# A change to a kernel

A Trainium2 kernel in raw Bass. Each change is traced through the code before it is run; then its result is given, and at the end why.

## The inputs

From the reference program:

~~~python
D_MODEL = 1024
BATCH = 1
SEQ = 512
DEPTH = 1
SSM_HEADS = 16
SSM_HEAD_DIM = 64
SSM_WIDTH = SSM_HEADS * SSM_HEAD_DIM
SSM_GROUPS = 2
SSM_STATE = 128
CONV_WIDTH = 4
CHUNK = 128
CONV_DIM = SSM_WIDTH + 2 * SSM_GROUPS * SSM_STATE
ATT_HEADS = 16
ATT_HEAD_DIM = 64
ATT_WIDTH = ATT_HEADS * ATT_HEAD_DIM
Q_BLOCK = 128
MIX_WIDTH = SSM_WIDTH + ATT_WIDTH
D_FF = 4 * D_MODEL
SPLITS = [SSM_WIDTH,
          SSM_WIDTH + CONV_DIM,
          SSM_WIDTH + CONV_DIM + SSM_HEADS,
          SSM_WIDTH + CONV_DIM + SSM_HEADS + ATT_WIDTH,
          SSM_WIDTH + CONV_DIM + SSM_HEADS + 2 * ATT_WIDTH,
          SSM_WIDTH + CONV_DIM + SSM_HEADS + 3 * ATT_WIDTH]
IN_COLS = SPLITS[-1] + ATT_HEADS
DEEPNORM_ALPHA = (2.0 * DEPTH) ** 0.25
DEEPNORM_BETA = (8.0 * DEPTH) ** -0.25
LN_EPS = 1e-5
RMS_EPS = 1e-5
HEAD_DIM = 64
N_Q_HEADS = 8
N_KV_HEADS = 2
Q_REP = N_Q_HEADS // N_KV_HEADS
ATTN_WIDTH = N_Q_HEADS * HEAD_DIM
KV_WIDTH = N_KV_HEADS * HEAD_DIM
WINDOW = 128
def setup_inputs(seed=0):
    out = dict(first_inputs(seed))
    for name, value in second_inputs(seed + 1).items():
        if name != "x":
            out[name + "_2"] = value
    return out
def setup_inputs(seed=0):
    import zlib
    import numpy as np
    out = dict(_drawn_inputs(seed))
    spreads = {}
    factors = {'conv_b': 6.241,
     'ln1_b': 2.981,
     'ln2_b': 3.117,
     'b_in_2': 3.012,
     'sinks_2': 50.595,
     'ln_v_g_2': 5.92,
     'ln_v_b_2': 25.869,
     'b_spatial_2': 4.199,
     'b_router_2': 3.664,
     'b_gate_2': 8.0,
     'b_up_2': 8.0,
     'b_down_2': 6.376,
     'ln2_b_2': 2.851,
     'b_out_2': 2.905}
    for name, (base, spread) in spreads.items():
        noise = np.random.default_rng([zlib.crc32(name.encode()), seed]).standard_normal(out[name].shape)
        drawn = base * np.exp(spread * noise) if base else spread * noise
        out[name] = __import__('jax').numpy.asarray(drawn.astype(out[name].dtype))
    for name, factor in factors.items():
        out[name] = (out[name] * factor).astype(out[name].dtype)
    return out
~~~

## The kernel

This version passes the check below. Parts that the changes do not touch are left out, as marked.

~~~python
from contextlib import ExitStack
import concourse.bass as bass
from concourse import mybir
F32 = mybir.dt.float32
BF16 = mybir.dt.bfloat16
I32 = mybir.dt.int32
U32 = mybir.dt.uint32
ALU = mybir.AluOpType
ACT = mybir.ActivationFunctionType
AX_X = mybir.AxisListType.X
P = 128
D = 1024
S = 512
T = S // P
KB = D // P
HALF = 512
# ... lines 17 to 26 left out
C_Z, C_XBC, C_DT, C_Q, C_F = 0, 1024, 2560, 2576, 5648
# ... lines 28 to 30 left out
EXPERTS = 32
# ... lines 32 to 40 left out
SLOT = 4096
RING = 4
# ... lines 43 to 46 left out
def plan_weights(A):
    w_ada, w_in, w_out = A["w_ada"][0], A["w_in"][0], A["w_out"][0]
    plan = []
# ... lines 50 to 52 left out
    gates = 0
    for kind, n in cols:
        c0 = (C_XBC if kind == "xbc" else C_Z) + HALF * n
# ... lines 56 to 62 left out
    for q in range(4):
        plan.append((("out", q), D, [(0, SLOT, rows_of(w_out, q * HALF, 4, 0, D))]))
    for g, kind in ((g, kind) for g in range(FG) for kind in range(2)):
        for h in range(2 if kind == 0 else 0):
            plan.append((("up", g, h), HALF, [(0, SLOT, rows_of(A["w_ff_in"][0], 0, KB, g * D + h * HALF, HALF))]))
        for h in range(2 if kind == 1 else 0):
            plan.append((("down", g, h), D, [(0, SLOT, rows_of(A["w_ff_out"][0], g * D + h * HALF, 4, 0, D))]))
    w2 = A["w_in_2"][0]
    plan.append((("q2",), HALF, [(0, SLOT, rows_of(w2, 0, KB, 0, HALF))]))
    plan.append((("kv2",), 2 * P, [(0, KB * 2 * P, rows_of(w2, 0, KB, HALF, 2 * P))]))
    plan.append((("g2",), HALF, [(0, SLOT, rows_of(w2, 0, KB, 1280, HALF))]))
    plan.append((("u2",), HALF, [(0, SLOT, rows_of(w2, 0, KB, 768, HALF))]))
    for q in range(2):
        plan.append((("out2", q), D, [(0, SLOT, rows_of(A["w_out_2"][0], q * HALF, 4, 0, D))]))
    return plan
class Weights:
    def __init__(self, nc, ctx, A):
        self.plan = plan_weights(A)
        self.index = {c[0]: n for n, c in enumerate(self.plan)}
# ... lines 82 to 87 stand in the diff
            self.value.append(count[n % RING])
        self.final = count
    def view(self, key):
        n = self.index[key]
        row = self.plan[n][1]
        size = sum(x[1] for x in self.plan[n][2])
        at = (n % RING) * SLOT
        return self.ring[:, at:at + size].rearrange("p (k n) -> p k n", n=row)
# ... lines 96 to 106 stand in the diff
                sp.dma_start(dst, src).then_inc(self.landed[n % RING], 16)
    def upto(self, sp, stop):
        keys = [c[0] for c in self.plan[self.sent:stop]]
# ... lines 110 to 114 left out
    def step(ins):
        count[0] += 1
        ins.then_inc(sem, 1)
        eng.wait_ge(sem, count[0])
    return step
def bc_mid(ap, n):
    return ap.unsqueeze(1).to_broadcast([ap.shape[0], n, ap.shape[-1]])
def bc_last(ap, n):
    return ap.unsqueeze(2).to_broadcast([ap.shape[0], ap.shape[-1], n])
R_C, R_SSMW, R_ATTW, R_CB, R_CW = 0, 8, 16, 24, 36
R_SH1, R_SC1, R_SH2, R_SC2, R_B2 = 84, 92, 100, 108, 116
R_ALL = 121
def stage_prepare(nc, A, G):
    with ExitStack() as ctx:
        def sb(name, shape, dt=F32):
            return ctx.enter_context(nc.sbuf_tensor(name, shape, dt))
        sem = G.sem
# ... lines 132 to 134 left out
        mod_rows = sb("mod_rows", [P, HALF])
        mod_col = sb("mod_col", [P, 2 * KB])
        params_in, x_in, consts, ident_ok = sem("params_in"), sem("x_in"), sem("consts"), sem("ident_ok")
        pcol_t, pcol_ok, cact_ok = sem("pcol_t"), sem("pcol_ok"), sem("cact_ok")
        rows_ok, cols_done, mod_ok = sem("rows_ok"), sem("cols_done"), sem("mod_ok")
# ... lines 140 to 143 left out
        ps = G.ps
        b_ada = A["b_ada"][0].rearrange("(r n) -> r n", n=P)
        block = ctx.enter_context(nc.Block())
        @block.sync
        def _(sp):
            sp.dma_start(c_rows[:], A["c"].rearrange("a (r n) -> (a r) n", n=P)).then_inc(c_in, 16)
            G.W.upto(sp, RING)
            for t in range(T):
                sp.dma_start(x_tok[:, t, :], A["x"][0, t * P:(t + 1) * P, :]).then_inc(x_in, 16)
            G.W.upto(sp, RING + 4)
        @block.gpsimd
        def _(pool):
            nc.gpsimd.memset(G.ident[:], 0.0).then_inc(consts, 1)
            nc.gpsimd.memset(G.tri[:], 1.0).then_inc(consts, 1)
            nc.gpsimd.memset(G.strict[:], 1.0).then_inc(consts, 1)
            nc.gpsimd.memset(G.ones[:], 1.0).then_inc(consts, 1)
            nc.gpsimd.memset(G.late[:], 0.0).then_inc(consts, 1)
            nc.gpsimd.memset(G.ident_bf[:], 0.0).then_inc(consts, 1)
# ... lines 162 to 168 stand in the diff
            keep(G.ident, ALU.not_equal, 0, -1, 1, 1.0).then_inc(ident_ok, 1)
            keep(G.ident_bf, ALU.not_equal, 0, -1, 1, 1.0).then_inc(ident_ok, 1)
            keep(G.tri, ALU.is_ge, 0, 1, -1, 0.0).then_inc(ident_ok, 1)
            keep(G.strict, ALU.is_gt, 0, 1, -1, 0.0).then_inc(ident_ok, 1)
            keep(G.late, ALU.is_ge, 0, 1, -1, NEG).then_inc(ident_ok, 1)
# ... lines 174 to 180 stand in the diff
            pool.dma_start(G.w_dtf[:, :, 0:16], rows_of(wi, 0, KB, C_DT, 16)).then_inc(G.dtf_in, 16)
            pool.dma_start(G.w_dtf[:, :, 16:32], rows_of(wi, 0, KB, C_F, 16)).then_inc(G.dtf_in, 16)
            for n, name in enumerate(("dt_bias", "f_bias", "a_log")):
                pool.dma_start(G.head_rows[:, 16 * n:16 * n + 16],
                               A[name][0:1, :].to_broadcast([P, 16])).then_inc(G.dtf_in, 16)
        @block.scalar
        def _(act):
            parts = [
# ... lines 189 to 193 left out
                (R_SH1, b_ada[0:16, :]),
                (R_SH2, b_ada[24:40, :]),
# ... lines 196 to 204 left out
                act.dma_start(dsk2[:], A["d_skip"][0].rearrange("(j a) -> a j", a=2)).then_inc(params_in, 16)
            act.wait_ge(c_done, 1)
            nc.scalar.activation(G.c_act[:], ps[:, 3, 0:KB], ACT.Silu).then_inc(cact_ok, 1)
# ... lines 208 to 216 stand in the diff
                                     scale=mod_col[:, KB + k:KB + k + 1]).then_inc(h_odd_ok, 1)
        @block.tensor
        def _(pe):
            pe.wait_ge(c_in, 16)
            pe.wait_ge(ident_ok, 8)
            nc.tensor.transpose(ps[:, 3, 0:KB], c_rows[:], G.ident[0:KB, 0:KB]).then_inc(c_done, 1)
            def transpose_x(k):
                if k >= 4:
                    pe.wait_ge(h_odd_ok if k % 2 else h_ok, k // 2 - 1)
                for t in range(T):
                    m = nc.tensor.transpose(ps[:, 4 + k % 4, t * P:(t + 1) * P], x_tok[:, t, k * P:(k + 1) * P],
                                            G.ident[:])
                m.then_inc(xt_done, 1)
            pe.wait_ge(cact_ok, 1)
            for k in range(KB):
                G.W.wait(pe, ("ada1", k // 2))
                w = G.W.view(("ada1", k // 2))
                for j in range(4):
                    m = nc.tensor.matmul(ps[32 * j:32 * j + 1, 2, :], G.c_act[:, k:k + 1],
                                         w[:, k % 2, j * HALF:(j + 1) * HALF], start=(k == 0), stop=(k == KB - 1))
                if k % 2:
                    m.then_inc(G.W.used, 1)
                if k == 3:
                    pe.wait_ge(params_in, 16 * 11)
                    nc.tensor.transpose(ps[:, 0, 0:R_ALL], prow[:], G.ident[0:R_ALL, 0:R_ALL]).then_inc(pcol_t, 1)
                    nc.tensor.matmul(ps[:, 1, 0:KB], halves[:], dsk2[:], start=True, stop=True).then_inc(dsk_ok, 1)
# ... lines 243 to 252 stand in the diff
                transpose_x(k)
        @block.vector
        def _(dve):
# ... lines 256 to 270 stand in the diff
                                        mod_col[:, k:k + 1], ALU.mult, ALU.add).then_inc(h_ok, 1)
def stage_streams(nc, A, G):
    with ExitStack() as ctx:
        def sb(name, shape, dt=F32):
            return ctx.enter_context(nc.sbuf_tensor(name, shape, dt))
        sem = G.sem
        ps = G.ps
        PAD = CONV_W - 1
        raw = sb("conv_in", [P, 3, PAD + S])
        acc = sb("conv_acc", [P, 2, S])
# ... lines 281 to 284 left out
        lnu = sb("dtf_ln", [P, T, 32])
        r = sb("dtf_r", [P, T, 32])
        sign = sb("sign_row", [P, 32])
# ... lines 288 to 294 stand in the diff
        conv_step, rate_ok, av_ok, sums_done, sums_ok = (sem(x) for x in (
            "conv_step", "rate_ok", "av_ok", "sums_done", "sums_ok"))
# ... lines 297 to 303 stand in the diff
        def _(sp):
            G.W.upto(sp, G.W.index[("qkv", 0)] + RING)
            sp.wait_ge(rows_ok, 2)
            sp.dma_start(G.sums_dram[0:16, :], rows[0:16, :]).then_inc(G.sums_out, 16)
            sp.dma_start(G.sums_dram[16:32, :], rows[32:48, :]).then_inc(G.sums_out, 16)
        @block.gpsimd
        def _(pool):
            nc.gpsimd.memset(raw[:, :, 0:PAD], 0.0).then_inc(pads, 1)
# ... lines 312 to 330 stand in the diff
            nc.scalar.activation(mul[:, 0:16], G.head_rows[:, 32:48], ACT.Exp).then_inc(rate_ok, 1)
            act.wait_ge(mag_ok, 1)
            nc.scalar.activation(e[:], mag[:], ACT.Exp, scale=-1.0).then_inc(e_ok, 1)
            act.wait_ge(u_ok, 1)
            nc.scalar.activation(lnu[:], u[:], ACT.Ln).then_inc(ln_ok, 1)
            def silu_conv(n):
                act.wait_ge(conv_acc, n + 1)
                nc.scalar.activation(G.xbcT[:, n, :], acc[:, n % 2, :], ACT.Silu,
# ... lines 339 to 344 stand in the diff
                act.wait_ge(f_done, n + 1)
                if n < XB:
                    if n >= 3:
                        act.wait_ge(conv_acc, n - 2)
                    nc.scalar.copy(raw[:, n % 3, PAD:], ps[:, n % 4, :]).then_inc(f_read, 1)
                else:
                    nc.scalar.activation(G.mixT[:, n - XB, :], ps[:, n % 4, :], ACT.Silu).then_inc(f_read, 1)
                if 1 <= n <= XB:
                    silu_conv(n - 1)
        @block.tensor
# ... lines 355 to 382 stand in the diff
                    nc.tensor.matmul(ps[:, 6, 64 + 16 * t:80 + 16 * t], G.tri[:], G.av[:, t, 0:16], start=True, stop=True)
                    nc.tensor.matmul(ps[:, 6, 16 * t:16 * t + 16], G.ones[:], G.av[:, t, 0:16], start=True, stop=True)
                for t in range(T):
                    at = slice(t * P, (t + 1) * P)
                    nc.tensor.matmul(ps[0:16, 7, at], G.av[:, t, 0:16], G.tri[:], start=True, stop=True)
                    for b in range(t):
                        nc.tensor.matmul(ps[32:48, 7, at], G.av[:, b, 16:32], G.ones[:], start=(b == 0), stop=False)
                    m = nc.tensor.matmul(ps[32:48, 7, at], G.av[:, t, 16:32], G.tri[:], start=(t == 0), stop=True)
                m.then_inc(sums_done, 1)
            n = 0
            for c, key in enumerate([("xbc", 0), ("xbc", 1), ("xbc", 2), ("z", 0), ("z", 1)]):
                G.W.wait(pe, key)
                w = G.W.view(key)
                for b in range(4):
                    if n >= 4:
                        pe.wait_ge(f_read, n - 3)
                    for k in range(KB):
                        m = nc.tensor.matmul(ps[:, n % 4, :], w[:, k, b * P:(b + 1) * P], G.hT[:, k, :],
                                             start=(k == 0), stop=(k == KB - 1))
                    m.then_inc(f_done, 1)
# ... lines 403 to 423 stand in the diff
            dve.wait_ge(e_ok, 1)
            nc.vector.tensor_scalar(u[:], e[:], 1.0, None, ALU.add).then_inc(u_ok, 1)
            dve.wait_ge(u_ok, 1)
# ... lines 427 to 437 left out
            def sums():
                dve.wait_ge(sums_done, 1)
                nc.vector.tensor_copy(rows[0:16, :], ps[0:16, 7, :]).then_inc(rows_ok, 1)
                nc.vector.tensor_scalar(rows[32:48, :], ps[32:48, 7, :], -1.0, None, ALU.mult).then_inc(rows_ok, 1)
# ... lines 442 to 447 stand in the diff
                if n >= 2:
                    dve.wait_ge(acc_free, n - 1)
                w = G.pcol[:, R_CW:R_CW + CONV_W * XB].rearrange("p (w n) -> p w n", n=XB)
                a = acc[:, n % 2, :]
                cstep(nc.vector.tensor_scalar(a, raw[:, n % 3, 0:S], w[:, 0, n:n + 1], None, ALU.mult))
                for i in range(1, CONV_W):
# ... lines 454 to 470 stand in the diff
    STEPS = T * 2
    UNITS = T * 2
    FROM = [P * (b * T - b * (b - 1) // 2) for b in range(T)]
    with ExitStack() as ctx:
        def sb(name, shape, dt=F32):
            return ctx.enter_context(nc.sbuf_tensor(name, shape, dt))
        sem = G.sem
        ps = G.ps
        B_PROJ, B_LOG, B_TR, B_X, B_Y, B_PV = 0, 2, 4, 5, 6, 7
        qT = sb("qT", [P, 2, S])
        kT = sb("kT", [P, 2, S])
        vv = sb("v_tok", [P, 2, T, P])
        nb = sb("key_bias", [P, 2, S])
        lg = sb("probs", [P, 4, S])
# ... lines 485 to 502 left out
        def _(sp):
            sp.wait_ge(G.sums_out, 32)
            for j in range(PAIRS):
# ... lines 506 to 509 left out
                sp.dma_start(acsb[:], G.sums_dram[8 * g:8 * g + 8, c * P:(c + 1) * P].unsqueeze(0)
                             .to_broadcast([P, 8, P])).then_inc(acs_in, 16)
                if j:
                    sp.wait_ge(q["logits_read"], UNITS * j)
                sp.dma_start(nb[:], G.sums_dram[16 + 2 * j:18 + 2 * j, :].unsqueeze(0)
                             .to_broadcast([P, 2, S])).then_inc(nb_in, 16)
# ... lines 516 to 537 left out
        def _(act):
# ... lines 539 to 557 left out
            def ssm_first(n):
# ... lines 559 to 561 left out
                nc.scalar.copy(bt[:], ps[:, B_Y, 0:P]).then_inc(q["bt_ready"], 1)
# ... lines 563 to 569 left out
            def values_read(jj):
                act.wait_ge(q["pv_done"], jj + 1)
                nc.scalar.copy(G.mixT[:, 8 + jj, :], ps[:, B_PV, :]).then_inc(q["pv_read"], 1)
# ... lines 573 to 598 left out
        def _(pe):
            def proj(j, m, tiles=range(T), depth=range(KB)):
# ... lines 601 to 603 left out
                if m == 0 and 0 in depth:
                    G.W.wait(pe, ("qkv", j))
# ... lines 606 to 616 left out
                if T - 1 in tiles and KB - 1 in depth:
                    x.then_inc(q["proj_done"], 1)
                    if m == 2:
                        pe.wait_ge(q["proj_done"], n + 1)
                        nc.tensor.nop().then_inc(G.W.used, 1)
# ... lines 622 to 653 left out
            def ssm_in(n):
                c, g = n // 2, n % 2
                at = slice(c * P, (c + 1) * P)
# ... lines 657 to 723 left out
        def _(dve):
# ... lines 725 to 774 left out
            def ssm_out(n):
                c, g = n // 2, n % 2
                at = slice(c * P, (c + 1) * P)
# ... lines 778 to 800 left out
            def turned(U):
# ... lines 802 to 824 left out
class Norm:
    def __init__(self, nc, ctx, G, name, gain, shift):
        def sem(x):
            return G.sem(f"{name}_{x}")
        self.nc, self.G, self.gain, self.shift = nc, G, gain, shift
        self.u_ok, self.var_ok, self.root_ok = sem("u_ok"), sem("var_ok"), sem("root_ok")
        self.normed, self.step, self.gain_in = sem("normed"), sem("step"), sem("gain_in")
# ... lines 832 to 836 left out
    def load(self, eng):
        eng.dma_start(self.gb[:, 0, :], self.gain.to_broadcast([P, D])).then_inc(self.gain_in, 16)
        eng.dma_start(self.gb[:, 1, :], self.shift.to_broadcast([P, D])).then_inc(self.gain_in, 16)
# ... lines 840 to 865 left out
def stage_out(nc, A, G):
    with ExitStack() as ctx:
        def sb(name, shape, dt=F32):
            return ctx.enter_context(nc.sbuf_tensor(name, shape, dt))
        sem = G.sem
        ps = G.ps
# ... lines 872 to 876 left out
        a_done, y_done, ya_ok, y_read, x_in, turned, h_ok = (sem(x) for x in (
# ... lines 878 to 891 left out
        def _(act):
# ... lines 893 to 897 left out
            def copy_x(t):
                act.wait_ge(turned, t + 1)
# ... lines 900 to 912 left out
        def _(pe):
            def half(t, banks, k0, done):
                for h in range(2):
                    for k in range(k0, k0 + KB):
                        if t == 0 and h == 0:
                            pe.wait_ge(scaled, k + 1)
                            G.W.wait(pe, ("out", k // 4))
# ... lines 920 to 930 left out
            def turn_x(t):
# ... lines 932 to 935 left out
                m.then_inc(turned, 1)
# ... lines 937 to 950 left out
            nc.tensor.nop().then_inc(G.W.used, 4)
            turn_x(3)
        @block.vector
        def _(dve):
# ... lines 955 to 973 left out
            gate = G.gate[:, 0, :].rearrange("p (h n) -> p h n", h=2)
# ... lines 975 to 1001 left out
            dve.wait_ge(turned, T)
            for k in range(4, KB):
                nc.vector.tensor_scalar(G.hT[:, k, (T - 1) * P:], ps[:, TURN[T - 1][1], (k % 4) * P:(k % 4 + 1) * P],
                                        G.mod2[:, KB + k:KB + k + 1], G.mod2[:, k:k + 1], ALU.mult, ALU.add).then_inc(h_ok, 1)
# ... lines 1006 to 1039 left out
def stage_ffn(nc, A, G):
    with ExitStack() as ctx:
        def sb(name, shape, dt=F32):
            return ctx.enter_context(nc.sbuf_tensor(name, shape, dt))
        sem = G.sem
        ps = G.ps
# ... lines 1046 to 1053 left out
        turned, h_ok = sem("turned2"), sem("x2T_ok")
        zeros, zeros_ok = sb("zeros", [P, D]), sem("zeros_ok")
# ... lines 1056 to 1088 left out
        def _(act):
# ... lines 1090 to 1093 left out
            for g in range(FG):
                for j in range(2):
                    act.wait_ge(seven.done, seven.product(2 * g, "P1", j))
                    nc.scalar.copy(result("C21", j), bank(2 * g, "P1", j)).then_inc(seven.p1_kept, 1)
                for name in seven.ORDER if g == 0 else ():
                    for j in range(2):
                        act.wait_ge(seven.done, seven.product(1, name, j))
                        nc.scalar.copy(kept(name)[:, j, :], bank(1, name, j)).then_inc(seven.kept_act, 1)
            def copy_x(t):
                act.wait_ge(turned, t + 1)
# ... lines 1104 to 1115 left out
        def _(pe):
            def landed(f):
                for h in range(2):
                    G.W.wait(pe, (("up", "down")[f % 2], f // 2, h))
            def operands_ready(f, name):
                g = f // 2
                if name in ("P1", "P2" if f % 2 else "P3"):
                    G.W.wait(pe, (("up", "down")[f % 2], g, 0 if name == "P1" else 1))
# ... lines 1124 to 1131 left out
            def bank_ready(f, name, j):
# ... lines 1133 to 1137 left out
                held = {"P6": "P1", "P5": "P2", "P4": "P6"}.get(name)
                if held and f % 2:
                    seven.wait_kept(pe, g, held, j)
# ... lines 1141 to 1146 left out
            def seven_products(f):
                for name in seven.ORDER:
                    operands_ready(f, name)
                    x, y = x_operand(f, seven.X_OF[name]), y_operand(f, seven.Y_OF[name])
                    for j in range(2):
# ... lines 1152 to 1157 left out
                        else:
                            for b in range(2):
                                at = (2 * j + b) * P
# ... lines 1161 to 1165 left out
                nc.tensor.nop().then_inc(G.W.used, 2)
            def turn_x(t):
# ... lines 1168 to 1173 left out
                m.then_inc(turned, 1)
            def last_down():
# ... lines 1176 to 1192 left out
                nc.tensor.nop().then_inc(G.W.used, 2)
# ... lines 1194 to 1198 left out
        def _(dve):
# ... lines 1200 to 1207 left out
            def up(g):
# ... lines 1209 to 1211 left out
                for h in range(2):
                    G.W.wait(dve, ("up", g, h))
# ... lines 1214 to 1243 left out
            def down(g):
# ... lines 1245 to 1253 left out
                for h in range(2):
                    G.W.wait(dve, ("down", g, h))
# ... lines 1256 to 1283 left out
            for t in range(T):
                x, mv = G.X[:, t, :], ln.mv
                for h in range(2):
                    n = 2 * t + h
                    at = slice(h * HALF, (h + 1) * HALF)
                    add(n)
                    dve.wait_ge(dn_read, n + 1)
                    nc.vector.tensor_tensor(out_rows(t, h), out_rows(t, h), G.gate[:, 1, at], ALU.mult).then_inc(gated, 1)
# ... lines 1292 to 1305 left out
            dve.wait_ge(turned, T)
            nc.vector.tensor_copy(G.hT[:, 4:8, (T - 1) * P:], ps[:, 3, :].rearrange("p (k n) -> p k n", n=P)).then_inc(h_ok, 1)
def stage_second(nc, A, G):
    NB = 2 * T
    with ExitStack() as ctx:
        def sb(name, shape, dt=F32):
            return ctx.enter_context(nc.sbuf_tensor(name, shape, dt))
        sem = G.sem
        ps = G.ps
# ... lines 1315 to 1343 left out
        def _(sp):
# ... lines 1345 to 1356 left out
            sp.dma_start(G.b_router[:], A["b_router_2"][0:1, :].to_broadcast([P, EXPERTS])).then_inc(G.router_in, 16)
# ... lines 1358 to 1384 left out
        def _(act):
# ... lines 1386 to 1414 left out
            for b in range(2):
                act.wait_ge(q["sgT_done"], 2 * b + 2)
                nc.scalar.copy(mixT[:, 4 + 2 * b + 1, :], ps[:, 4 + 2 * b + 1, :]).then_inc(q["sgT_ok"], 1)
            def copy_x(t):
                act.wait_ge(q["turned"], t + 1)
# ... lines 1420 to 1431 left out
        def _(pe):
            G.W.wait(pe, ("q2",))
# ... lines 1434 to 1441 left out
            nc.tensor.nop().then_inc(G.W.used, 1)
            G.W.wait(pe, ("kv2",))
# ... lines 1444 to 1453 left out
            nc.tensor.nop().then_inc(G.W.used, 1)
            def token_major(n):
                key = ("g2",) if n < T else ("u2",)
                G.W.wait(pe, key)
# ... lines 1458 to 1465 left out
                if t == T - 1:
                    pe.wait_ge(q["tm_done"], n + 1)
                    nc.tensor.nop().then_inc(G.W.used, 1)
# ... lines 1469 to 1506 left out
            def spatial_turned():
# ... lines 1508 to 1510 left out
                nc.tensor.transpose(ps[:, 7, 0:8], bsp_rows[:], G.ident[0:8, 0:8]).then_inc(q["wt_done"], 1)
# ... lines 1512 to 1543 left out
            for h in range(2):
                G.W.wait(pe, ("out2", h))
# ... lines 1546 to 1554 left out
            def turn_x(t):
# ... lines 1556 to 1561 left out
                m.then_inc(q["turned"], 1)
# ... lines 1563 to 1584 left out
        def _(dve):
# ... lines 1586 to 1605 left out
            nc.vector.tensor_scalar(kT[:], ps[:, 4, :], G.pcol[:, R_B2 + 4:R_B2 + 5], None, ALU.add).then_inc(q["k_ok"], 1)
# ... lines 1607 to 1638 left out
            def gate_mean():
                dve.wait_ge(q["gelu_ok"], T)
                nc.vector.tensor_reduce(gs[:, 0, :], g3, AX_X, ALU.add).then_inc(q["gn_mid2"], 1)
# ... lines 1642 to 1654 left out
            for n in range(NB):
# ... lines 1656 to 1663 left out
                c0 = P + HALF if n < T else P
                nc.vector.tensor_tensor(x, ps[:, n % 2, :], tb[:, c0:c0 + HALF], ALU.add).then_inc(q["tm_read"], 1)
# ... lines 1666 to 1727 left out
            dve.wait_ge(q["turned"], T)
# ... lines 1729 to 1731 left out
def stage_route(nc, A, G):
    TK = T * TOP_K
    E = EXPERTS
    ctx = G.stage
    def sb(name, shape, dt=F32):
        return ctx.enter_context(nc.sbuf_tensor(name, shape, dt))
    sem = G.sem
    ps = G.ps
    X = G.experts
# ... lines 1741 to 1758 left out
    G.late_tiles = [colhot[:, 4 * n:4 * n + 4, :].rearrange("p a s -> p (a s)") for n in range(4)]
    G.late_tiles += [slothot[:, 4 * n:4 * n + 4].rearrange("p a b s -> p (a b s)") for n in range(4)]
    nrow = sb("slots_row", [P, E])
    key = sb("order_key", [E, E])
# ... lines 1763 to 1768 left out
    before = sb("slots_before", [E, E])
# ... lines 1770 to 1779 left out
    G.list_ok = list_ok
    share_ok, share_turned, tables_ok = (sem("rt_" + x) for x in ("share_ok", "share_turned", "gate_matrix_T_ok"))
    G.share_T_ok = tables_ok
# ... lines 1783 to 1796 left out
    def _(act):
# ... lines 1798 to 1803 left out
        nc.scalar.copy(X.share_T[:], ps[0:E, 5, :]).then_inc(tables_ok, 1)
# ... lines 1805 to 1838 left out
    def _(dve):
        step = chain(dve, q["step"])
# ... lines 1841 to 1894 left out
        for h in range(2):
            at = slice(8 * h, 8 * h + 8)
# ... lines 1897 to 1926 left out
class Experts:
    MATS = 3
    PARTS = 4
    B_BIAS = 2
    def __init__(self, nc, ctx, A, G):
        self.nc, self.A = nc, A
# ... lines 1933 to 1937 left out
        self.rows_in = [ctx.enter_context(nc.semaphore(f"{x}_bias_rows_in")) for x in ("gate", "up")]
        self.xg = ctx.enter_context(nc.sbuf_tensor("slot_x", [P, HALF], F32))
        self.ids = ctx.enter_context(nc.sbuf_tensor("slot_ids", [P, 1], I32))
        self.down_rows_in = ctx.enter_context(nc.semaphore("down_bias_rows_in"))
        self.share_T = ctx.enter_context(nc.sbuf_tensor("gate_matrix_T", [EXPERTS, S], F32))
        self.landed = [[ctx.enter_context(nc.semaphore(f"expert_landed{m}_{c}")) for c in range(self.PARTS)]
                       for m in range(self.MATS)]
    def load(self, sp, m, c, e, place=None):
# ... lines 1946 to 1960 left out
def stage_experts(nc, A, G):
    X = G.experts
    PARTS = X.PARTS
    ctx = G.stage
    def sb(name, shape, dt=F32):
        return ctx.enter_context(nc.sbuf_tensor(name, shape, dt))
    sem = G.sem
    ps = G.ps
# ... lines 1969 to 1972 left out
    hT, xTu = (x.rearrange("p (j n) -> p j n", n=P) for x in G.late_tiles[6:8])
# ... lines 1974 to 1978 left out
    held = sem("ex_held")
# ... lines 1980 to 1992 left out
    used = [[sem(f"ex_{x}_used{c}") for c in range(PARTS)] for x in ("gate", "up", "down")]
# ... lines 1994 to 2007 left out
    def _(sp):
# ... lines 2009 to 2012 left out
        for p in range(1, EXPERTS):
# ... lines 2014 to 2019 left out
            for m in turns:
                for c in range(PARTS):
# ... lines 2022 to 2024 left out
                    else:
                        sp.wait_ge(used[m][c], end)
                        X.load(sp, m, c, e)
        for a, name in enumerate(("ln2_g_2", "ln2_b_2")):
            sp.dma_start(gain_shift[:, a, :], A[name][0:1, :].to_broadcast([P, D])).then_inc(q["gain_in"], 16)
# ... lines 2030 to 2034 left out
    def _(pool):
        def hold(i):
            if not (isinstance(i, int) and i == 0):
                pool.wait_ge(held, i)
            nc.gpsimd.tensor_tensor(tick[:, 1:2], tick[:, 0:1], tick[:, 0:1], ALU.add).then_inc(held, 1)
        def gather(i):
            at = slice(i, i + 1) if isinstance(i, int) else bass.ds(i, 1)
            nc.gpsimd.tensor_copy(ids[:], G.slot_tokens[:, at]).then_inc(q["ids_ok"], 1)
# ... lines 2043 to 2051 left out
        nc.gpsimd.memset(tick[:, 2:3], 0.0).then_inc(held, 1)
# ... lines 2053 to 2067 left out
    def _(act):
# ... lines 2069 to 2074 left out
        def x_for_gate(i):
            act.wait_ge(q["x_turned"], i + 1)
            nc.scalar.copy(flat(xTg), ps[:, B_X, :]).then_inc(q["xg_ok"], 1)
        def x_for_up(i):
            nc.scalar.copy(flat(xTu), ps[:, B_X, :]).then_inc(q["xu_ok"], 1)
        def gate_copy(i):
# ... lines 2081 to 2083 left out
            nc.scalar.copy(side_by_side(gate_tok), paired(ps[:, B_G, :])).then_inc(q["g_copied"], 1)
        def up_copy(i):
# ... lines 2086 to 2088 left out
            nc.scalar.copy(side_by_side(up_tok), paired(ps[:, B_U, :])).then_inc(q["u_copied"], 1)
# ... lines 2090 to 2097 left out
        def move_gate(i):
            at = G.slot_source[0:1, i:i + 1] if isinstance(i, int) else G.slot_source[0:1, bass.ds(i, 1)]
# ... lines 2100 to 2128 left out
    def _(pe):
# ... lines 2130 to 2158 left out
        def product(lhs, bank, m, parts, landed, slot=None):
            for c in parts:
# ... lines 2161 to 2170 left out
                x.then_inc(used[m][c], 1)
# ... lines 2172 to 2230 left out
    def _(dve):
        def columns(i, which):
            src = G.slot_bias[0:1, i:i + 1] if isinstance(i, int) else G.slot_bias[0:1, bass.ds(i, 1)]
            at = dve.value_load(src, min_val=0, max_val=(EXPERTS - 1) * 2 * KB)
# ... lines 2235 to 2237 left out
        def gate(i):
# ... lines 2239 to 2257 left out
        def result(i, first):
# ... lines 2259 to 2261 left out
            at = slice(i, i + 1) if isinstance(i, int) else bass.ds(i, 1)
            nc.vector.tensor_scalar(y, ps[:, B_D, :], G.slot_gates[:, at], None, ALU.mult).then_inc(q["y_ok"], 1)
# ... lines 2264 to 2279 left out
        nc.vector.tensor_scalar(away[:], G.iota[:, 0:T], -float(P), None, ALU.mult).then_inc(away_ok, 1)
# ... lines 2281 to 2291 left out
        step = chain(dve, q["step"])
# ... lines 2293 to 2320 left out
def make_shared(nc, ctx, A):
    def sb(name, shape, dt=F32):
        return ctx.enter_context(nc.sbuf_tensor(name, shape, dt))
    def sem(name):
        return ctx.enter_context(nc.semaphore(name))
    G = Shared()
    G.ps = ctx.enter_context(nc.psum_tensor("banks", [P, 8, HALF], F32))
    G.ident, G.tri, G.strict, G.ones, G.late = (sb(x, [P, P]) for x in ("ident", "tri", "strict", "ones", "late"))
    G.ident_bf, G.causal_bf, G.before_bf = (sb(x, [P, P], BF16) for x in ("ident_bf", "causal_bf", "before_bf"))
    G.pcol = sb("param_cols", [P, P])
    G.mod2 = sb("mod2_cols", [P, 2 * KB])
    G.c_act = sb("c_act", [P, KB])
    G.hT = sb("hT", [P, KB, S])
    G.sums_dram = nc.dram_tensor("running_sums", [32, S], F32)
    G.h_dram = nc.dram_tensor("h_halves", [2 * S, HALF], F32)
    G.y_dram = nc.dram_tensor("expert_rows", [LIST * CAP, D], F32)
    G.h_out, G.y_out, G.y_zeroed = sem("h_out"), sem("y_out"), sem("y_zeroed")
    G.sums_out, G.decays_ok, G.dtf_in = sem("sums_out"), sem("decays_ok"), sem("dtf_in")
    G.gate_bias_in, G.xg_in = sem("gate_bias_in"), sem("xg_in")
    G.router_in = sem("router_in")
# ... lines 2341 to 2343 left out
        G.stage = ctx
        G.block = ctx.enter_context(nc.Block())
        stage_route(nc, A, G)
        stage_experts(nc, A, G)
def run_stage(nc, A, G, stage, last=False):
    with ExitStack() as ctx:
        made = []
        def sem(name):
            made.append(ctx.enter_context(nc.semaphore(name)))
            return made[-1]
        G.sem = sem
# ... lines 2355 to 2361 left out
def build(nc, A):
    with ExitStack() as ctx:
        G = make_shared(nc, ctx, A)
        def sbc(c, name, shape, dt=F32):
            return c.enter_context(nc.sbuf_tensor(name, shape, dt))
        with ExitStack() as first:
            G.W = Weights(nc, first, A)
            with ExitStack() as gates:
# ... lines 2370 to 2384 left out
                G.X = ctx.enter_context(nc.sbuf_tensor("X", [P, T, D], F32, side="right"))
# ... lines 2386 to 2401 left out
        G.gates = sbc(ctx, "choice_gates", [P, T, TOP_K])
        G.choice_row = sbc(ctx, "choice_row", [P, T * TOP_K], I32)
        G.slot_tokens = sbc(ctx, "slot_tokens", [P, LIST], I32)
        G.slot_bias = sbc(ctx, "slot_bias_at", [P, LIST], I32)
        G.slot_need = sbc(ctx, "slot_need", [P, LIST], I32)
        G.end_slot = sbc(ctx, "end_slot", [P, EXPERTS], I32)
        G.slot_gates = sbc(ctx, "slot_gates", [P, LIST])
        G.slot_place = sbc(ctx, "slot_token_place", [P, LIST])
        G.order = sbc(ctx, "expert_order", [P, EXPERTS], I32)
        G.slot_source = sbc(ctx, "slot_source", [P, LIST], I32)
        G.last_slot = sbc(ctx, "last_slot", [P, 1], I32)
# ... lines 2413 to 2439 left out
~~~

## The check

Each version is built for the chip and then run in the instruction-level simulator with its race detector on. The run must end, and the outputs must be finite and agree with the reference within bounds. A version can fail by a data race, a semaphore race, a deadlock, NaN or inf, wrong values, a read of memory that it has not written, or a refusal by the build. The simulator fills memory that was never written with NaN and refuses most reads of bytes that still belong to an earlier tile. The race detector takes semaphore waits and drains, with what follows from them, as order. Queue order serves between TensorE's matmuls and transposes, except in the row-tile case below; on another engine it does not order a compute instruction's write after an earlier compute instruction's read, whatever the distance. It also counts as data races, when nothing orders them, two engines on one PSUM bank and 32-partition quadrant, reads included; two matmuls from different row tiles of one tiling mode into one bank and quadrant; and two Pool instructions in which different Q7 cores both read or both write the same 16 partitions, the cores being counted from each operand's start partition. A wait on an engine's compute instruction covers its earlier compute instructions. Most reads of SBUF or PSUM bytes last written under another tensor's name are refused, padding included.

## Change 1, to the kernel above

~~~diff
--- before.py
+++ after.py
@@ -82,6 +82,8 @@
         self.ring = ctx.enter_context(nc.sbuf_tensor("weight_ring", [P, RING * SLOT], F32))
         self.landed = [ctx.enter_context(nc.semaphore(f"weights_landed{i}")) for i in range(RING)]
         self.used = ctx.enter_context(nc.semaphore("weights_used"))
+        self.weighed = ctx.enter_context(nc.semaphore("gate_rows_weighed"))
+        self.weighed2 = ctx.enter_context(nc.semaphore("gate_rows_weighed_pool"))
         self.value, count = [], [0] * RING
         for n, (_, _, parts) in enumerate(self.plan):
             count[n % RING] += 16 * len(parts)
@@ -96,11 +98,18 @@
     def wait(self, pe, key):
         n = self.index[key]
         pe.wait_ge(self.landed[n % RING], self.value[n])
+    def uses(self, key):
+        return sum(c[0][0] != "ada2" for c in self.plan[:self.index[key] + 1])
     def load(self, sp, keys):
         for key in keys:
             n = self.index[key]
             if n >= RING:
-                sp.wait_ge(self.used, n - RING + 1)
+                held = self.plan[n - RING][0]
+                if held[0] == "ada2":
+                    sp.wait_ge(self.weighed, held[1] + 1)
+                    sp.wait_ge(self.weighed2, held[1] + 1)
+                else:
+                    sp.wait_ge(self.used, self.uses(held))
             at = (n % RING) * SLOT
             for off, size, src in self.plan[n][2]:
                 dst = self.ring[:, at + off:at + off + size].rearrange("p (k n) -> p k n", n=src.shape[-1])
@@ -162,7 +171,8 @@
             nc.gpsimd.memset(G.causal_bf[:], 0.0).then_inc(consts, 1)
             nc.gpsimd.memset(G.before_bf[:], 0.0).then_inc(consts, 1)
             nc.gpsimd.memset(halves[:], 1.0).then_inc(consts, 1)
-            pool.wait_ge(consts, 9)
+            nc.gpsimd.memset(mod_rows[:], 0.0).then_inc(consts, 1)
+            pool.wait_ge(consts, 10)
             def keep(tile, op, base, step, mult, fill):
                 return nc.gpsimd.affine_select(out=tile[:], in_=tile[:], compare_op=op, fill=fill, base=base,
                                                pattern=[[step, P]], channel_multiplier=mult)
@@ -174,7 +184,7 @@
             keep(G.causal_bf, ALU.is_ge, 0, -1, 1, NEG).then_inc(ident_ok, 1)
             keep(G.before_bf, ALU.is_gt, 0, 1, -1, NEG).then_inc(ident_ok, 1)
             keep(halves, ALU.is_ge, 0, 1, -HEAD, 0.0).then_inc(consts, 1)
-            pool.wait_ge(consts, 10)
+            pool.wait_ge(consts, 11)
             keep(halves, ALU.is_ge, HEAD - 1, -1, HEAD, 0.0).then_inc(ident_ok, 1)
             wi = A["w_in"][0]
             pool.wait_ge(G.W.landed[3], 16)
@@ -208,9 +218,10 @@
             act.wait_ge(dsk_ok, 1)
             nc.scalar.copy(G.d_col[:], ps[:, 1, 0:KB]).then_inc(dsk_ok, 1)
             act.wait_ge(G.W.used, 4)
+            act.wait_ge(consts, 10)
             for j in range(2, 4):
                 nc.scalar.copy(mod_rows[32 * j:32 * j + 1, :], ps[32 * j:32 * j + 1, 2, :]).then_inc(rows_ok, 1)
-            act.wait_ge(mod_ok, 4)
+            act.wait_ge(mod_ok, 2)
             for k in range(1, KB, 2):
                 act.wait_ge(xt_done, k + 1)
                 nc.scalar.activation(G.hT[:, k, :], ps[:, 4 + k % 4, :], ACT.Identity, bias=mod_col[:, k:k + 1],
@@ -243,10 +254,8 @@
             pe.wait_ge(rows_ok, 4)
             pe.wait_ge(dsk_ok, 2)
             pe.wait_ge(pcol_ok, 1)
-            for n in range(16):
-                j, seg = n // 4, n % 4
-                m = nc.tensor.matmul(ps[:, j, n:n + 1], mod_rows[32 * j:32 * j + 1, seg * P:(seg + 1) * P],
-                                     G.ones[32 * j:32 * j + 1, 0:1], start=True, stop=True)
+            for seg in range(4):
+                m = nc.tensor.transpose(ps[:, 0, seg * P:(seg + 1) * P], mod_rows[:, seg * P:(seg + 1) * P], G.ident[:])
             m.then_inc(cols_done, 1)
             pe.wait_ge(x_in, 16 * T)
             for k in range(KB):
@@ -256,15 +265,18 @@
             dve.wait_ge(pcol_t, 1)
             nc.vector.tensor_copy(G.pcol[:, 0:R_ALL], ps[:, 0, 0:R_ALL]).then_inc(pcol_ok, 1)
             dve.wait_ge(G.W.used, 4)
+            dve.wait_ge(consts, 10)
             for j in range(2):
                 nc.vector.tensor_copy(mod_rows[32 * j:32 * j + 1, :], ps[32 * j:32 * j + 1, 2, :]).then_inc(rows_ok, 1)
             dve.wait_ge(cols_done, 1)
-            for j in range(4):
-                at = slice(4 * j, 4 * j + 4)
-                nc.vector.scalar_tensor_tensor(out=mod_col[:, at], in0=ps[:, j, at], scalar=float(j // 2),
-                                               in1=G.pcol[:, R_SH1 + 4 * j:R_SH1 + 4 * j + 4], op0=ALU.add,
-                                               op1=ALU.add).then_inc(mod_ok, 1)
-            dve.wait_ge(mod_ok, 4)
+            turned = ps[:, 0, :].rearrange("p (s j c) -> p j s c", j=4, c=32)[:, :, :, 0]
+            for m in range(2):
+                nc.vector.scalar_tensor_tensor(out=mod_col[:, KB * m:KB * m + KB].rearrange("p (j s) -> p j s", s=4),
+                                               in0=turned[:, 2 * m:2 * m + 2, :], scalar=float(m),
+                                               in1=G.pcol[:, R_SH1 + KB * m:R_SH1 + KB * m + KB]
+                                               .rearrange("p (j s) -> p j s", s=4),
+                                               op0=ALU.add, op1=ALU.add).then_inc(mod_ok, 1)
+            dve.wait_ge(mod_ok, 2)
             for k in range(0, KB, 2):
                 dve.wait_ge(xt_done, k + 1)
                 nc.vector.tensor_scalar(G.hT[:, k, :], ps[:, 4 + k % 4, :], mod_col[:, KB + k:KB + k + 1],
@@ -288,7 +300,10 @@
         mul = sb("rate_row", [P, 32])
         rows = sb("sum_rows", [48, S])
         gates = sb("gate_rows", [P, 2, HALF])
-        bg = sb("gate_bias", [P, 2, D])
+        bg = sb("gate_bias_rows", [P, HALF])
+        weighed = sb("gate_weighed", [P, 4 * D])
+        part = sb("dtf_parts", [P, S])
+        fold = sb("dtf_fold", [P, 32])
         f_done, f_read, conv_acc, conv_free = sem("f_done"), sem("f_read"), sem("conv_acc_ok"), sem("conv_free")
         pads, dtf_done, dtf_ok, mag_ok, e_ok, u_ok, ln_ok = (sem(x) for x in (
             "pads", "dtf_done", "dtf_step", "mag_ok", "e_ok", "u_ok", "ln_ok"))
@@ -297,7 +312,8 @@
         diff_ok, rows_ok, g_rows, g_all, gcols, gstep = (sem(x) for x in (
             "diff_ok", "rows_ready", "g_rows", "g_all", "gcols", "gstep"))
         acc_free = sem("acc_free")
-        gates_done = sem("gates_done")
+        gates_done, weigh_step, part_done, part_ok, fold_ok = (sem(x) for x in (
+            "gates_done", "weigh_step", "dtf_part_done", "dtf_part_ok", "dtf_fold_ok"))
         FB = XB + KB
         block = ctx.enter_context(nc.Block())
         @block.sync
@@ -312,19 +328,28 @@
             nc.gpsimd.memset(sign[:, 0:16], 1.0).then_inc(pads, 1)
             nc.gpsimd.memset(sign[:, 16:32], -1.0).then_inc(pads, 1)
             nc.gpsimd.memset(mul[:, 16:32], -1.0).then_inc(pads, 1)
+            nc.gpsimd.memset(gates[:], 0.0).then_inc(pads, 1)
             for m, c0 in ((0, 2 * D), (1, 5 * D)):
-                pool.dma_start(bg[:, m, :], A["b_ada"][0:1, c0:c0 + D].to_broadcast([P, D])).then_inc(G.gate_bias_in, 16)
+                for h in range(2):
+                    q = 64 * m + 32 * h
+                    pool.dma_start(bg[q:q + 1, :], A["b_ada"][0:1, c0 + h * HALF:c0 + (h + 1) * HALF])\
+                        .then_inc(G.gate_bias_in, 16)
+            for k in range(KB):
+                G.W.wait(pool, ("ada2", k))
+                w, total = G.W.view(("ada2", k))[:, 0, 2 * D:], weighed[:, 2 * D:]
+                if k == 0:
+                    nc.gpsimd.tensor_scalar(total, w, G.c_act[:, 0:1], None, ALU.mult).then_inc(G.W.weighed2, 1)
+                else:
+                    nc.gpsimd.tensor_scalar(w, w, G.c_act[:, k:k + 1], None, ALU.mult).then_inc(weigh_step, 1)
+                    pool.wait_ge(weigh_step, k)
+                    pool.wait_ge(G.W.weighed2, k)
+                    nc.gpsimd.tensor_tensor(total, total, w, ALU.add).then_inc(G.W.weighed2, 1)
             pool.wait_ge(g_rows, 8)
             for m in range(2):
                 for h in range(2):
                     q = 64 * m + 32 * h
                     nc.gpsimd.partition_broadcast(G.gate[:, m, h * HALF:(h + 1) * HALF],
-                                                  gates[q:q + 1, m, :]).then_inc(g_all, 1)
-            pool.wait_ge(G.gate_bias_in, 32)
-            pool.wait_ge(g_all, 4)
-            nc.gpsimd.tensor_tensor(G.gate[:], G.gate[:], bg[:], ALU.add).then_inc(g_all, 1)
-            pool.wait_ge(g_all, 5)
-            nc.gpsimd.tensor_scalar(G.gate[:], G.gate[:], 1.0, None, ALU.add).then_inc(g_all, 1)
+                                                  gates[q:q + 1, 0, :]).then_inc(g_all, 1)
         @block.scalar
         def _(act):
             act.wait_ge(G.dtf_in, 16 * 5)
@@ -339,6 +364,9 @@
                                      bias=G.pcol[:, R_CB + n:R_CB + n + 1]).then_inc(acc_free, 1)
             act.wait_ge(pads, 1)
             for n in range(FB):
+                if n == 1:
+                    act.wait_ge(part_done, 1)
+                    nc.scalar.copy(part[:], ps[:, 7, :]).then_inc(part_ok, 1)
                 if n == 6:
                     act.wait_ge(diff_ok, 1)
                     nc.scalar.activation(G.decays[:], G.decays[:], ACT.Exp).then_inc(G.decays_ok, 1)
@@ -355,28 +383,32 @@
         def _(pe):
             def narrow():
                 pe.wait_ge(G.dtf_in, 16 * 5)
+                for r in range(2):
+                    for g in range(4):
+                        m = nc.tensor.matmul(ps[32 * g:32 * g + 32, 7, :], G.w_dtf[:, 2 * g + r, :], G.hT[:, 2 * g + r, :],
+                                             start=(r == 0), stop=(r == 1))
+                m.then_inc(part_done, 1)
+            def narrow_tokens():
+                pe.wait_ge(part_ok, 1)
+                pe.wait_ge(fold_ok, 1)
                 for t in range(T):
-                    for k in range(KB):
-                        m = nc.tensor.matmul(ps[:, 7, t * 32:t * 32 + 32], G.hT[:, k, t * P:(t + 1) * P],
-                                             G.w_dtf[:, k, :], start=(k == 0), stop=(k == KB - 1))
+                    m = nc.tensor.matmul(ps[:, 6, t * 32:t * 32 + 32], part[:, t * P:(t + 1) * P], fold[:],
+                                         start=True, stop=True)
                 m.then_inc(dtf_done, 1)
             def gate_cols():
                 pe.wait_ge(g_rows, 8)
-                for i in range(16):
-                    b, h, seg = i // 8, (i % 8) // 4, i % 4
-                    q = (64 if b == 0 else 0) + 32 * h
-                    m = nc.tensor.matmul(ps[:, 4 + (q // 32 + 2) % 4, 128 + i:129 + i],
-                                         gates[q:q + 1, b, seg * P:(seg + 1) * P], G.ones[q:q + 1, 0:1], start=True, stop=True)
+                for seg in range(4):
+                    m = nc.tensor.transpose(ps[:, 6, seg * P:(seg + 1) * P], gates[:, 1, seg * P:(seg + 1) * P], G.ident[:])
                 m.then_inc(gcols, 1)
-            def gate_chunk(k):
-                G.W.wait(pe, ("ada2", k))
-                w = G.W.view(("ada2", k))
+            def gate_sums():
+                pe.wait_ge(G.W.weighed, KB)
+                pe.wait_ge(G.W.weighed2, KB)
                 for b in range(2):
                     for j in range(4):
                         c0 = b * 2048 + j * HALF
-                        m = nc.tensor.matmul(ps[32 * j:32 * j + 1, 4 + b, :], G.c_act[:, k:k + 1], w[:, 0, c0:c0 + HALF],
-                                             start=(k == 0), stop=(k == KB - 1))
-                m.then_inc(G.W.used, 1)
+                        m = nc.tensor.matmul(ps[32 * j:32 * j + 1, 4 + b, :], G.ones[:, 0:1], weighed[:, c0:c0 + HALF],
+                                             start=True, stop=True)
+                m.then_inc(gates_done, 1)
             def sums():
                 pe.wait_ge(av_ok, 1)
                 for t in range(T):
@@ -403,21 +435,23 @@
                     n += 1
                     if n == 1:
                         narrow()
-                    if n == 3:
+                    if n == 2:
+                        narrow_tokens()
+                    if n == 4:
                         sums()
+                    if n == FB - 2:
+                        gate_sums()
                     if n == FB - 1:
                         gate_cols()
                 pe.wait_ge(f_done, n)
                 nc.tensor.nop().then_inc(G.W.used, 1)
-                if c < 4:
-                    gate_chunk(2 * c)
-                    gate_chunk(2 * c + 1)
         @block.vector
         def _(dve):
             step = chain(dve, dtf_ok)
+            nc.vector.tensor_reduce(fold[:], G.ident[:].rearrange("p (g h) -> p h g", h=32), AX_X, ALU.add).then_inc(fold_ok, 1)
             dve.wait_ge(dtf_done, 1)
-            dve.wait_ge(pads, 4)
-            step(nc.vector.tensor_tensor(v[:], ps[:, 7, 0:T * 32].rearrange("p (t h) -> p t h", h=32),
+            dve.wait_ge(pads, 5)
+            step(nc.vector.tensor_tensor(v[:], ps[:, 6, 0:T * 32].rearrange("p (t h) -> p t h", h=32),
                                          bc_mid(G.head_rows[:, 0:32], T), ALU.add))
             step(nc.vector.tensor_tensor(v[:], v[:], bc_mid(sign[:], T), ALU.mult))
             nc.vector.scalar_tensor_tensor(out=mag[:], in0=v[:], scalar=-1.0, in1=v[:], op0=ALU.mult, op1=ALU.max).then_inc(mag_ok, 1)
@@ -442,6 +476,15 @@
                 step(nc.vector.tensor_copy(G.acs[:], ps[:, 6, 64:128]))
                 step(nc.vector.tensor_copy(G.decays[:, 0:64], ps[:, 6, 0:64]))
                 nc.vector.tensor_tensor(G.decays[:, 64:128], G.decays[:, 0:64], G.acs[:], ALU.subtract).then_inc(diff_ok, 1)
+            def weigh(k):
+                G.W.wait(dve, ("ada2", k))
+                w, total = G.W.view(("ada2", k))[:, 0, 0:2 * D], weighed[:, 0:2 * D]
+                if k == 0:
+                    nc.vector.tensor_scalar(total, w, G.c_act[:, 0:1], None, ALU.mult).then_inc(G.W.weighed, 1)
+                else:
+                    dve.wait_ge(G.W.weighed, k)
+                    nc.vector.scalar_tensor_tensor(out=total, in0=w, scalar=G.c_act[:, k:k + 1], in1=total,
+                                                   op0=ALU.mult, op1=ALU.add).then_inc(G.W.weighed, 1)
             cstep = chain(dve, conv_step)
             for n in range(XB):
                 dve.wait_ge(f_read, n + 1)
@@ -454,17 +497,30 @@
                     m = nc.vector.scalar_tensor_tensor(out=a, in0=raw[:, n % 3, i:i + S], scalar=w[:, i, n:n + 1],
                                                        in1=a, op0=ALU.mult, op1=ALU.add)
                     cstep(m) if i < CONV_W - 1 else m.then_inc(conv_acc, 1)
-                if n == 3:
+                if n == 4:
                     sums()
-            dve.wait_ge(G.W.used, G.W.index[("ada2", KB - 1)] + 1)
+                if n in (1, 2, 5, 6, 9, 10):
+                    weigh((1, 2, 5, 6, 9, 10).index(n))
+            weigh(KB - 2)
+            weigh(KB - 1)
+            dve.wait_ge(G.gate_bias_in, 64)
+            dve.wait_ge(gates_done, 1)
             for b in range(2):
                 for j in range(4):
-                    nc.vector.tensor_copy(gates[32 * j:32 * j + 1, b, :], ps[32 * j:32 * j + 1, 4 + b, :]).then_inc(g_rows, 1)
+                    q = slice(32 * j, 32 * j + 1)
+                    if b == j // 2:
+                        nc.vector.scalar_tensor_tensor(out=gates[q, 0, :], in0=ps[q, 4 + b, :], scalar=1.0, in1=bg[q, :],
+                                                       op0=ALU.add, op1=ALU.add).then_inc(g_rows, 1)
+                    else:
+                        nc.vector.tensor_copy(gates[q, 1, :], ps[q, 4 + b, :]).then_inc(g_rows, 1)
             dve.wait_ge(gcols, 1)
-            for i in range(4):
-                at = slice(4 * i, 4 * i + 4)
-                nc.vector.scalar_tensor_tensor(out=G.mod2[:, at], in0=ps[:, 4 + i, 128 + 4 * i:132 + 4 * i],
-                                               scalar=float(i // 2), in1=G.pcol[:, R_SH2 + 4 * i:R_SH2 + 4 * i + 4],
+            turned = ps[:, 6, :].rearrange("p (s j c) -> p j s c", j=4, c=32)[:, :, :, 0]
+            for m in range(2):
+                j0 = 2 - 2 * m
+                nc.vector.scalar_tensor_tensor(out=G.mod2[:, KB * m:KB * m + KB].rearrange("p (j s) -> p j s", s=4),
+                                               in0=turned[:, j0:j0 + 2, :], scalar=float(m),
+                                               in1=G.pcol[:, R_SH2 + KB * m:R_SH2 + KB * m + KB]
+                                               .rearrange("p (j s) -> p j s", s=4),
                                                op0=ALU.add, op1=ALU.add).then_inc(gstep, 1)
 def stage_mixer(nc, A, G):
     PAIRS = ATT_HEADS // 2
~~~

### Trace

1. The hunks, in order.
- Weights: adds `weighed` and `weighed2`; `load` waits on both where the held chunk is "ada2", else on `used` with the count from `uses`.
- stage_prepare, Pool: `mod_rows` is zeroed; the `consts` waits become 10 and 11.
- ACT and DVE: wait `consts` 10 before the row copies; `mod_ok` becomes 2.
- PE: 16 one-column matmuls become 4 transposes into bank 0; DVE reads them through `turned`.
- stage_streams buffers: `bg` becomes [P, 512]; `weighed`, `part`, `fold` are new; new semaphores `weigh_step`, `part_done`, `part_ok`, `fold_ok`.
- Pool: zeroes `gates`, loads four bias rows, weighs columns 2D to 4D of each ada2 chunk, broadcasts.
- ACT: in its loop at n == 1, copies bank 7 to `part`.
- PE: `narrow` makes partial sums in bank 7; `narrow_tokens` puts dt/f in bank 6; `gate_sums` replaces `gate_chunk`; `gate_cols` transposes.
- DVE: builds `fold`, reads bank 6, calls `weigh`, and ends with new gate rows and mod2.

2. Ring counts. The plan puts four ada1 chunks first. `upto(sp, RING + 4)` loads entries 4 to 7, whose held entries are 0 to 3; `uses` gives 1, 2, 3, 4, matching the ada1 increments of `used`. No ada2 wait falls in stage_prepare. The exact order of later entries is in left-out lines; the old PE loop implies xbc0, a0, a1, xbc1, a2, a3, and so on.

3. `consts` in stage_prepare. Memsets: ident, tri, strict, ones, late, ident_bf, causal_bf, before_bf, halves are 9; `mod_rows` makes 10. The first `halves` select raises it to 11 only after Pool has waited 10. Value 10 therefore needs all ten memsets, and it covers `mod_rows` for ACT and DVE. `ident_ok` still counts 8: ident, ident_bf, tri, strict, late, causal_bf, before_bf, halves.

4. Is the new column layout right? Transpose seg puts mod_rows row q, column seg*128 + p at ps[p, 0, seg*128 + q]. `turned` splits 512 as s=4, j=4, c=32 and takes c=0, so q = 32j. For m=0, j = 0, 1 give columns 4j + s; for m=1, j = 2, 3 give 8 + 4(j-2) + s. The old n = 4j + seg is the same. Unused rows are zeros from the memset, so no NaN enters the transpose. Bank 0 was read by the `pcol` copy, and `pe.wait_ge(pcol_ok, 1)` precedes the overwrite.

5. Partial dt/f sums. Each matmul has a full 128-partition contraction and a 32-row output at 32g, so the four are column tiles of bank 7. r=0 starts and r=1 stops in each quadrant; by the Trainium skill's PSUM page the zero region is bank by quadrant, so group g does not clear its neighbours' bits. `fold` [p, h] sums ident[p, 32g+h] over g, which is 1 where p mod 32 = h. The second matmul sums the four quadrants: the value is right if it is ever reached.

6. When is it reached? The signals are followed from the start of stage_streams.
PE: after block 0 (n = 1), `narrow()` waits `dtf_in`, issues eight matmuls, raises `part_done` to 1. Block 1 runs (n = 2, no `f_read` wait as n < 4). Then `narrow_tokens()`: `pe.wait_ge(part_ok, 1)` and `pe.wait_ge(fold_ok, 1)`. Only after both comes `m.then_inc(dtf_done, 1)`.
DVE: `fold` first, so `fold_ok` is 1 given ident from the previous stage. Then `dve.wait_ge(dtf_done, 1)`.
Who raises `part_ok`? Only ACT: `nc.scalar.copy(part[:], ps[:, 7, :]).then_inc(part_ok, 1)`, inside `for n in range(FB)` at n == 1.

7. What does ACT pass before that loop? In printed order at block level: `act.wait_ge(G.dtf_in, 16 * 5)`, the `mul` Exp, `act.wait_ge(mag_ok, 1)`, the `e` Exp, `act.wait_ge(u_ok, 1)`, the Ln. Then `def silu_conv`, `act.wait_ge(pads, 1)` and the loop. The first two waits after `dtf_in` are not inside a function; their indentation is that of the body, and no hunk moves them.

8. Who raises `mag_ok`? DVE, on the `scalar_tensor_tensor` writing `mag`. It follows `dve.wait_ge(dtf_done, 1)`, then the two `step` calls on `v`. That is the only increment in the printed lines, and it reads v, which comes from bank 6.
So ACT waits mag_ok (0) <- DVE waits dtf_done (0) <- PE waits part_ok (0) <- ACT's copy, behind the mag_ok wait. The cycle is closed.

9. Could another line break it? In the version before, `narrow` wrote bank 7 and raised `dtf_done` with no ACT step, so ACT could stand at `mag_ok` safely. The only `part_ok` increment is the one in the loop. An engine runs its stream in order, and a wait holds what follows, so ACT cannot jump to n == 1. No timing opens this; `part_done` being 1 does not help.

10. Remaining places, briefly. Pool weighing: each k waits `weigh_step` k and `weighed2` k, both reachable. The operands are SBUF only, legal for Pool. It reads the upper 2D columns and writes them in place; DVE reads the lower 2D, so the bytes are disjoint. With DVE stuck, `weighed` stays 0 and the ring also stops, as a consequence.
`gate_sums` gets 8 of each signal after DVE's six in-loop weighs and two final ones; `gates_done` is then read by DVE. These lie beyond the stop.
Space: `bg` shrinks by 6 KiB per partition, while `weighed` adds 16 KiB, `part` 2 KiB and `fold` 128 bytes, about 12 KiB more. The total cannot be formed with buffers left out.

11. Does anything fail earlier? In stage_prepare the changed accesses close by `consts`, `rows_ok`, `pcol_ok`, `cols_done` and `mod_ok`. In stage_streams before the halt, bank 7 has PE writes only, and banks 0 and 1 go PE to ACT under `f_done`. No race was found ahead of the stop.

12. Weighing: the three-engine cycle through `mag_ok`, `dtf_done` and `part_ok` is certain on every schedule. A space refusal is only an untotalled possibility. The forecast is that the run will halt in stage_streams with ACT, DVE and PE each waiting at value 0.

Verdict before the run: it deadlocks (chance of passing: 2 in 100).

### Result

The version deadlocked.

~~~text
DeadlockException: Deadlock detected!
simulate(): machine quiescent with 9 timeline(s) still parked — deadlock:
  Core 0: PE waits for ACT, ACT waits for DVE, DVE waits for PE.
  The program has branches, so an instruction said to be still to come may never run.
  Core 0: PE is stuck at I-514 (EventSemaphore, just before kernel.py:395): dtf_part_ok (Sem158) is 0 and must be >= 1. ACT I-411 (TensorCopy, kernel.py:369) would add 1, but comes 5 instructions after I-404, where ACT is stuck.
  Core 0: ACT is stuck at I-404 (Activation, kernel.py:358): mag_ok (Sem139) is 0 and must be >= 1. DVE I-740 (TensorScalarPtr, kernel.py:457) would add 1, but comes 3 instructions after I-735, where DVE is stuck.
  Core 0: DVE is stuck at I-735 (EventSemaphore, just before kernel.py:454): dtf_done (Sem137) is 0 and must be >= 1. PE I-518 (Matmult, kernel.py:395) would add 1, but comes 4 instructions after I-514, where PE is stuck.
  Core 0: SP is stuck at I-302 (DMACopy, kernel.py:116): weights_used (Sem113) is 4 and must be >= 5. PE I-559 (EventSemaphore, just before kernel.py:432) would add 1, but comes 43 instructions after I-514, where PE is stuck; 25 more instructions would add to it.
  Core 0: PL is stuck at I-365 (TensorScalarPtr, kernel.py:343): weights_landed0 (Sem109) is 32 and must be >= 48. SP I-302 (DMACopy, kernel.py:116) 
~~~

## Trying a fix

Step 8 found this cycle: I-514 is PE at `dtf_part_ok` 0, I-404 is ACT at `mag_ok` 0, I-735 is DVE at `dtf_done` 0. SP's 4 of 5 follows from PE. ACT's `part` copy must precede its `mag_ok` wait.

~~~diff
--- before.py
+++ after.py
@@ -355,4 +355,6 @@
             act.wait_ge(G.dtf_in, 16 * 5)
             nc.scalar.activation(mul[:, 0:16], G.head_rows[:, 32:48], ACT.Exp).then_inc(rate_ok, 1)
+            act.wait_ge(part_done, 1)
+            nc.scalar.copy(part[:], ps[:, 7, :]).then_inc(part_ok, 1)
             act.wait_ge(mag_ok, 1)
             nc.scalar.activation(e[:], mag[:], ACT.Exp, scale=-1.0).then_inc(e_ok, 1)
@@ -365,7 +367,4 @@
             act.wait_ge(pads, 1)
             for n in range(FB):
-                if n == 1:
-                    act.wait_ge(part_done, 1)
-                    nc.scalar.copy(part[:], ps[:, 7, :]).then_inc(part_ok, 1)
                 if n == 6:
                     act.wait_ge(diff_ok, 1)
~~~

PE raises `part_done` after block 0 without needing `f_read`, so ACT's copy can release `narrow_tokens`, then `dtf_done` and `mag_ok`. Blocks 1 to 3 need no `f_read`, and `sums` waits `av_ok` before reusing banks 6 and 7. No buffer or count changes. The remaining risk is a fault beyond the old stop, in the weighing, the ring or the gate rows, resting partly on left-out lines; a pass is likely. Chance of passing: 82 in 100.

The patched version passed the check.

The run confirms that the deadlock is gone and that the version passes the check; the patched version was not run on a chip. The patch cures the fault. It moves the copy and keeps the rest of the change. The wait on `part_done` ahead of the `mag_ok` wait adds no order for what stands behind the `mag_ok` wait, because `mag_ok` already depended on `part_ok` through PE and DVE. DVE could also make the copy, after a wait on `part_done`, between the `fold` reduction and `dve.wait_ge(dtf_done, 1)`; that form was not run.

## Why change 1 failed

Each engine's stream stops at an unmet wait, so a signal must not stand behind a wait that depends on it; the code and the message give this rule. Before the change PE raised `dtf_done` without any ACT step, which protected ACT's early waits.

A chip would hang as well: the Trainium skill's page on debugging hangs names unsatisfiable semaphore waits as a cause. The failing version was not run on a chip.

The trace in hindsight. The forecast was right, and by the true cause. Steps 6 to 8 decided it.

Step 10 has two false statements. "each k waits `weigh_step` k and `weighed2` k" holds for k = 1 to 7; k = 0 waits on neither. That Pool "reads the upper 2D columns and writes them in place" also holds for k = 1 to 7 only; k = 0 writes its product into `total` and leaves the columns as they are. Step 11 says that before the halt "banks 0 and 1 go PE to ACT under `f_done`"; ACT halts at `mag_ok`, ahead of its loop, so it never reads them.

Step 2 inferred the order of entries from left-out lines. The stops agree with it: SP's wait for 5 fits entry 8 reusing the slot of `xbc` 0, and Pool lacks that slot's landing at 48. The patched version, which changes no buffer and passes, settles the space doubt of step 10.

To carry over. When a change routes a value through another engine, list every wait that stands before the new instruction on that engine, and check that none of them depends on the signal that instruction raises.
